# Startup schedule of the first FFN sublayer: order of the ada and weight loads, the second weight split, the context SiLU row and the shift matmuls across the SP, ACT, DVE and PE queues

A Trainium2 kernel in raw Bass, reviewed for correctness before it was run.

## The reference

~~~python
import jax, jax.numpy as jnp
from jax import lax
import numpy as np
D_MODEL = 1024
BATCH = 1
SEQ = 512
DEPTH = 2
GRID_W = 64
CTX_LEN = 256
D_MIX = D_MODEL
D_FOURIER = D_MIX // 2
FOURIER_GROUPS = 8
FOURIER_GW = D_FOURIER // FOURIER_GROUPS
D_MLSTM = D_MIX - D_FOURIER
MLSTM_HEADS = 4
MLSTM_HD = D_MLSTM // MLSTM_HEADS
N_GATE = 4 * MLSTM_HEADS
D_IN = D_FOURIER + 2 * D_MLSTM + N_GATE
CONV_K = 3
CHUNK = 128
D_FF = 2816
N_MOD = 9
FFN_RES = 0.5
EPS = 1e-6
kernel_name = "hybrid_fourier_mlstm_macaron_dit"
def rmsnorm(x, w):
    xf = x.astype(jnp.float32)
    y = xf * lax.rsqrt(jnp.mean(xf * xf, axis=-1, keepdims=True) + EPS)
    return (y * w.astype(jnp.float32)).astype(x.dtype)
def _mod(m, j):
    return m[..., 3 * j, :], m[..., 3 * j + 1, :], m[..., 3 * j + 2, :]
def _pre(x, nw, shift, scale):
    return rmsnorm(x, nw) * (1 + scale) + shift
def swiglu(h, w_in_ff, w_out_ff):
    gu = h @ w_in_ff
    g, u = gu[..., :D_FF], gu[..., D_FF:]
    return (jax.nn.silu(g) * u) @ w_out_ff
def _ffn_sublayer(x, mod, j, nw_pre, nw_post, w_in_ff, w_out_ff):
    shift, scale, gate = _mod(mod, j)
    y = swiglu(_pre(x, nw_pre, shift, scale), w_in_ff, w_out_ff)
    return x + FFN_RES * gate * rmsnorm(y, nw_post)
def fourier_mix(xf, w_fmix):
    b_, s_, _ = xf.shape
    xg = xf.astype(jnp.float32).reshape(b_, s_, FOURIER_GROUPS, FOURIER_GW)
    y = jnp.fft.fft2(xg, axes=(1, 3), norm="ortho").real.astype(xf.dtype)
    y = jnp.einsum("bsgc,gcd->bsgd", y, w_fmix)
    return y.reshape(b_, s_, D_FOURIER)
def grid_conv(x, w, b):
    b_, s_, c_ = x.shape
    rows = s_ // GRID_W
    img = x.reshape(b_, rows, GRID_W, c_)
    y = lax.conv_general_dilated(img, w[:, :, None, :].astype(x.dtype), (1, 1), "SAME",
                                 dimension_numbers=("NHWC", "HWIO", "NHWC"),
                                 feature_group_count=c_)
    return y.reshape(b_, s_, c_) + b
def seq_conv(x, w, b):
    c_ = x.shape[-1]
    y = lax.conv_general_dilated(x, w[:, None, :].astype(x.dtype), (1,), "SAME",
                                 dimension_numbers=("NWC", "WIO", "NWC"),
                                 feature_group_count=c_)
    return y + b
def _split_proj(u):
    xf = u[..., :D_FOURIER]
    xm = u[..., D_FOURIER:D_FOURIER + D_MLSTM]
    z = u[..., D_FOURIER + D_MLSTM:D_FOURIER + 2 * D_MLSTM]
    g = u[..., D_FOURIER + 2 * D_MLSTM:]
    return xf, xm, z, g
def _mlstm_inputs(xm, xconv, g, w_qkv, gate_b):
    b_, s_, _ = xm.shape
    heads = lambda t: t.reshape(b_, s_, MLSTM_HEADS, MLSTM_HD)
    q = jnp.einsum("bshd,hde->bhse", heads(xconv), w_qkv[0]).astype(jnp.float32)
    k = (jnp.einsum("bshd,hde->bhse", heads(xconv), w_qkv[1]) * MLSTM_HD ** -0.5).astype(jnp.float32)
    v = jnp.einsum("bshd,hde->bhse", heads(xm), w_qkv[2]).astype(jnp.float32)
    gp = g.astype(jnp.float32) + gate_b.reshape(-1).astype(jnp.float32)
    gp = jnp.transpose(gp.reshape(b_, s_, 4, MLSTM_HEADS), (2, 0, 3, 1))
    gates = (gp[0], jax.nn.log_sigmoid(gp[1]), gp[2], jax.nn.log_sigmoid(gp[3]))
    return q, k, v, gates
def _flip(t):
    return jnp.flip(t, axis=2)
def _chunk(t):
    return t.reshape(t.shape[:2] + (t.shape[2] // CHUNK, CHUNK) + t.shape[3:])
def mlstm_states(k, v, ig, lf, state0):
    kc, vc = _chunk(k), _chunk(v)
    igc, lfc = _chunk(ig), _chunk(lf)
    b = jnp.cumsum(lfc, axis=-1)
    b_tot = b[..., -1]
    a = b_tot[..., None] - b + igc
    m_loc = jnp.max(a, axis=-1)
    w = jnp.exp(a - m_loc[..., None])
    c_loc = jnp.einsum("bhcsd,bhcse->bhcde", vc * w[..., None], kc)
    n_loc = jnp.einsum("bhcs,bhcse->bhce", w, kc)
    def step(carry, xs):
        c_st, n_st, m_st = carry
        cl, nl, ml, bt = xs
        m_new = jnp.maximum(bt + m_st, ml)
        dec = jnp.exp(bt + m_st - m_new)
        inj = jnp.exp(ml - m_new)
        c_new = dec[..., None, None] * c_st + inj[..., None, None] * cl
        n_new = dec[..., None] * n_st + inj[..., None] * nl
        return (c_new, n_new, m_new), (c_st, n_st, m_st)
    xs = (jnp.moveaxis(c_loc, 2, 0), jnp.moveaxis(n_loc, 2, 0),
          jnp.moveaxis(m_loc, 2, 0), jnp.moveaxis(b_tot, 2, 0))
    final, prev = lax.scan(step, state0, xs)
    prev = tuple(jnp.moveaxis(t, 0, 2) for t in prev)
    return prev, final
def mlstm_outputs(q, k, v, ig, lf, prev):
    c_prev, n_prev, m_prev = prev
    qc, kc, vc = _chunk(q), _chunk(k), _chunk(v)
    igc, lfc = _chunk(ig), _chunk(lf)
    b = jnp.cumsum(lfc, axis=-1)
    log_inter = b + m_prev[..., None]
    log_intra = b[..., :, None] - b[..., None, :] + igc[..., None, :]
    scan_order = jnp.tril(jnp.ones((CHUNK, CHUNK), dtype=bool))
    log_intra = jnp.where(scan_order, log_intra, -jnp.inf)
    m_t = jnp.maximum(log_inter, jnp.max(log_intra, axis=-1))
    w_intra = jnp.exp(log_intra - m_t[..., None])
    w_inter = jnp.exp(log_inter - m_t)
    s = jnp.einsum("bhctd,bhcsd->bhcts", qc, kc) * w_intra
    num = (jnp.einsum("bhcts,bhcsd->bhctd", s, vc)
           + w_inter[..., None] * jnp.einsum("bhcde,bhcte->bhctd", c_prev, qc))
    den = jnp.sum(s, axis=-1) + w_inter * jnp.einsum("bhce,bhcte->bhct", n_prev, qc)
    h = num / jnp.maximum(jnp.abs(den), jnp.exp(-m_t))[..., None]
    return h.reshape(q.shape)
def _bidir_outputs(q, k, v, gates, prev_f, prev_b):
    i_f, f_f, i_b, f_b = gates
    h_f = mlstm_outputs(q, k, v, i_f, f_f, prev_f)
    h_b = mlstm_outputs(_flip(q), _flip(k), _flip(v), _flip(i_b), _flip(f_b), prev_b)
    return h_f + _flip(h_b)
def head_norm(h, w):
    mu = jnp.mean(h, axis=-1, keepdims=True)
    var = jnp.mean(jnp.square(h - mu), axis=-1, keepdims=True)
    hn = (h - mu) * lax.rsqrt(var + EPS)
    b_, _, s_, _ = h.shape
    hn = jnp.transpose(hn, (0, 2, 1, 3)).reshape(b_, s_, D_MLSTM)
    return hn * w.astype(jnp.float32)
def _combine(xf, h_sum, z, w_fmix, hn_w, w_out):
    yf = fourier_mix(xf, w_fmix)
    ym = head_norm(h_sum, hn_w).astype(z.dtype) * jax.nn.sigmoid(z)
    return jnp.concatenate([yf, ym], axis=-1) @ w_out
def setup_inputs(seed: int = 0) -> dict:
    key = jax.random.key(seed)
    ks = jax.random.split(key, 20)
    nrm = lambda k, shape, s: jax.random.normal(k, shape, jnp.float32) * s
    forget_bias = jnp.linspace(3.0, 6.0, MLSTM_HEADS, dtype=jnp.float32)
    gb = nrm(ks[14], (DEPTH, 4, MLSTM_HEADS), 0.1)
    gb = gb + jnp.stack([jnp.zeros_like(forget_bias), forget_bias,
                         jnp.zeros_like(forget_bias), forget_bias])[None]
    return {
        "x": nrm(ks[0], (BATCH, SEQ, D_MODEL), 1.0),
        "c": nrm(ks[1], (BATCH, D_MODEL), 1.0),
        "ctx": nrm(ks[2], (BATCH, CTX_LEN, D_MODEL), 1.0),
        "c_ctx": nrm(ks[3], (D_MODEL,), 1.0),
        "w_ada": nrm(ks[4], (DEPTH, D_MODEL, N_MOD * D_MODEL), 0.5 * D_MODEL ** -0.5),
        "b_ada": nrm(ks[5], (DEPTH, N_MOD * D_MODEL), 0.02),
        "norm_w": 1.0 + nrm(ks[6], (DEPTH, 6, D_MODEL), 0.05),
        "w_ff_in": nrm(ks[7], (DEPTH, 2, D_MODEL, 2 * D_FF), D_MODEL ** -0.5),
        "w_ff_out": nrm(ks[8], (DEPTH, 2, D_FF, D_MODEL), D_FF ** -0.5),
        "w_in": nrm(ks[9], (DEPTH, D_MODEL, D_IN), D_MODEL ** -0.5),
        "w_fmix": nrm(ks[10], (DEPTH, FOURIER_GROUPS, FOURIER_GW, FOURIER_GW), FOURIER_GW ** -0.5),
        "conv_w": nrm(ks[11], (DEPTH, CONV_K, CONV_K, D_MLSTM), (CONV_K * CONV_K) ** -0.5),
        "conv_b": nrm(ks[12], (DEPTH, D_MLSTM), 0.02),
        "w_qkv": nrm(ks[13], (DEPTH, 3, MLSTM_HEADS, MLSTM_HD, MLSTM_HD), MLSTM_HD ** -0.5),
        "gate_b": gb,
        "mlstm_norm_w": 1.0 + nrm(ks[15], (DEPTH, D_MLSTM), 0.05),
        "w_out": nrm(ks[16], (DEPTH, D_MIX, D_MODEL), D_MIX ** -0.5),
    }
def reference(x, c, ctx, c_ctx, w_ada, b_ada, norm_w, w_ff_in, w_ff_out, w_in, w_fmix,
              conv_w, conv_b, w_qkv, gate_b, mlstm_norm_w, w_out):
    b_ = x.shape[0]
    xl, xc = x, ctx
    zero = (jnp.zeros((b_, MLSTM_HEADS, MLSTM_HD, MLSTM_HD), jnp.float32),
            jnp.zeros((b_, MLSTM_HEADS, MLSTM_HD), jnp.float32),
            jnp.zeros((b_, MLSTM_HEADS), jnp.float32))
    for l in range(DEPTH):
        last = l == DEPTH - 1
        nw = norm_w[l]
        mod_l = (jax.nn.silu(c) @ w_ada[l] + b_ada[l]).reshape(b_, 1, N_MOD, D_MODEL)
        mod_c = (jax.nn.silu(c_ctx) @ w_ada[l] + b_ada[l]).reshape(N_MOD, D_MODEL)
        xl = _ffn_sublayer(xl, mod_l, 0, nw[0], nw[1], w_ff_in[l, 0], w_ff_out[l, 0])
        xc = _ffn_sublayer(xc, mod_c, 0, nw[0], nw[1], w_ff_in[l, 0], w_ff_out[l, 0])
        sh_l, sc_l, g_l = _mod(mod_l, 1)
        sh_c, sc_c, g_c = _mod(mod_c, 1)
        ul = _pre(xl, nw[2], sh_l, sc_l) @ w_in[l]
        uc = _pre(xc, nw[2], sh_c, sc_c) @ w_in[l]
        xf_l, xm_l, z_l, gp_l = _split_proj(ul)
        xf_c, xm_c, z_c, gp_c = _split_proj(uc)
        cv_l = jax.nn.silu(grid_conv(xm_l, conv_w[l], conv_b[l]))
        cv_c = jax.nn.silu(seq_conv(xm_c, conv_w[l, 1], conv_b[l]))
        q_l, k_l, v_l, gates_l = _mlstm_inputs(xm_l, cv_l, gp_l, w_qkv[l], gate_b[l])
        q_c, k_c, v_c, gates_c = _mlstm_inputs(xm_c, cv_c, gp_c, w_qkv[l], gate_b[l])
        prev_cf, st_f = mlstm_states(k_c, v_c, gates_c[0], gates_c[1], zero)
        prev_cb, st_b = mlstm_states(_flip(k_c), _flip(v_c), _flip(gates_c[2]),
                                     _flip(gates_c[3]), zero)
        prev_lf, _ = mlstm_states(k_l, v_l, gates_l[0], gates_l[1], st_f)
        prev_lb, _ = mlstm_states(_flip(k_l), _flip(v_l), _flip(gates_l[2]),
                                  _flip(gates_l[3]), st_b)
        h_l = _bidir_outputs(q_l, k_l, v_l, gates_l, prev_lf, prev_lb)
        y_l = _combine(xf_l, h_l, z_l, w_fmix[l], mlstm_norm_w[l], w_out[l])
        xl = xl + g_l * rmsnorm(y_l, nw[3])
        xl = _ffn_sublayer(xl, mod_l, 2, nw[4], nw[5], w_ff_in[l, 1], w_ff_out[l, 1])
        if not last:
            h_c = _bidir_outputs(q_c, k_c, v_c, gates_c, prev_cf, prev_cb)
            y_c = _combine(xf_c, h_c, z_c, w_fmix[l], mlstm_norm_w[l], w_out[l])
            xc = xc + g_c * rmsnorm(y_c, nw[3])
            xc = _ffn_sublayer(xc, mod_c, 2, nw[4], nw[5], w_ff_in[l, 1], w_ff_out[l, 1])
    return xl
_drawn_inputs = setup_inputs
def setup_inputs(seed=0):
    import zlib
    import numpy as np
    out = dict(_drawn_inputs(seed))
    spreads = {}
    factors = {'conv_b': 3.072, 'mlstm_norm_w': 4.469}
    for name, (base, spread) in spreads.items():
        noise = np.random.default_rng([zlib.crc32(name.encode()), seed]).standard_normal(out[name].shape)
        drawn = base * np.exp(spread * noise) if base else spread * noise
        out[name] = __import__('jax').numpy.asarray(drawn.astype(out[name].dtype))
    for name, factor in factors.items():
        out[name] = (out[name] * factor).astype(out[name].dtype)
    return out
~~~

## The kernel before

This version passed the check below.

Parts that the change does not touch are left out, as marked.

~~~python
from contextlib import ExitStack, contextmanager
import numpy as np
import concourse.bass as bass
from concourse import mybir
F32 = mybir.dt.float32
F32R = mybir.dt.float32r
BF16 = mybir.dt.bfloat16
ALU = mybir.AluOpType
ACT = mybir.ActivationFunctionType
AX_X = mybir.AxisListType.X
P = 128
D = 1024
KC = D // P
SEQ, CTX = 512, 256
TOK = SEQ + CTX
NT, NTL = TOK // P, SEQ // P
DEPTH = 2
D_FF = 2816
FC = D_FF // P
HEADS, HD = 4, 128
GW = 384
GT = GW // P
SLOT = 2048
HB = 512
EPS = 1e-6
NEG = -1e30
START = 1
HV = HD + 1
XN = 2 * KC * TOK
HG = FC * GW
A_H = XN
A_YS = A_H + 8 * GW
A_DUMMY = A_YS + 3 * D
A_XM = A_YS
A_QKVW = A_XM + HEADS * TOK
A_FW = A_QKVW + 12 * P
A_TRI = A_FW + 4 * P
A_DFTG = A_H + 2 * HG - 256
A_CONV = A_H + HG + 8 * GW
A_GATE = A_CONV + HEADS * TOK
A_DFT = 0
A_XAB = A_DFT + 4 * SEQ // 2 + 2 * CTX
A_HEAD = A_XAB + NT * P
HALVES = 9 * D // HB
UNITS_IN = {(0, 0): 4 * [2, 2, 2, 1] + [2, 2], (0, 2): 6 * [2, 1, 1], (1, 0): 4 * [2, 1] + 10 * [2]}
UNITS_OUT = {(0, 0): (range(10), (1, 3, 5, 7, 8, 9)), (0, 2): (range(10), (8, 9)), (1, 0): (range(10), (8, 9))}
LEAD = 4
ST = FC - LEAD
# ... lines 49 to 84 left out
SUBS = plan()
# ... lines 86 to 121 left out
def build(nc, x_in, w_ada0, w_ada_t, c_row_in, w_ff_in, w_ff_out, w_in, w_gates, w_out, w_qkv, cvec_in, gate_b_in,
          b_col_in, nw_col_in, nw_out_in, convw_in, convb_in, hn_w_in, fmix_in, dft_l_in, dft_c_in, dft_g_in, tri_in, x_out, gate_out_rows, nm_store, out):
    ctx = ExitStack()
    with ctx:
        def sb(name, shape, dt=F32):
            return ctx.enter_context(nc.sbuf_tensor(name, shape, dt))
        inner = ExitStack()
        t13 = inner.enter_context(nc.sbuf_tensor("t13", [P, 2, 2, KC // 2, GW], F32R))
# ... lines 130 to 132 left out
        xn_hi = inner.enter_context(nc.sbuf_tensor("xn_hi", [P, KC, TOK], F32R))
        xn_lo = inner.enter_context(nc.sbuf_tensor("xn_lo", [P, KC, TOK], F32R))
# ... lines 135 to 137 left out
        xT_first = inner.enter_context(nc.sbuf_tensor("xT_first", [P, KC, GW], F32))
# ... lines 139 to 143 left out
        w_sum = inner.enter_context(nc.sbuf_tensor("w_sum", [P, 2, 2, SLOT], F32))
# ... lines 145 to 148 left out
        junk = sb("junk", [P, D], BF16)
        silu_row = sb("silu_row", [P, 2, D])
        ada_col = sb("ada_col", [P, 4, 2])
        gate_row = sb("gate_row", [P, 2, D])
# ... lines 153 to 169 left out
        ps = ctx.enter_context(nc.psum_tensor("ps", [P, 8, 512], F32))
# ... lines 171 to 302 left out
        S = {}
        for name in (
            "c_in silu_one row_spread x_late mod_made mod_act early_consts consts pool_consts ada0_used dve_consts "
            "c_late shift_mm shift_read shift_sb shift_cols scale_one xT_sb first_mod first_act first_hi first_lo "
            "w_raw0 w_raw1 w_hi w_lo w_used "
            "ada_raw ada_used c_row silu_row fin_read gate_cols row_mm gate_sb gate_st silu_c "
            "silu h_done hj_hi hj_lo "
            "xs_out x_back t_f t_x t_hi t_lo s_add s_sum q_hi q_lo prod snap c11 c12 c22 silu11 "
# ... lines 311 to 315 left out
        ).split():
            S[name] = ctx.enter_context(nc.semaphore("s_" + name))
        S["shift_raw"] = [ctx.enter_context(nc.semaphore(f"s_shift_raw{i}")) for i in range(KC)]
        S["scale_raw"] = [ctx.enter_context(nc.semaphore(f"s_scale_raw{i}")) for i in range(KC)]
        S["x_first"] = [ctx.enter_context(nc.semaphore(f"s_x_first{i}")) for i in range(GT)]
        N_SLOTS = SUBS[-1]["slot"] + SUBS[-1]["in_slots"] + SUBS[-1]["k_slots"]
# ... lines 322 to 375 left out
        def mixer_act(act, sub, split_w, first_out, late_split, load_constants):
# ... lines 377 to 390 left out
            def conv_silu(h):
                act.wait_ge(S["conv"], 4 * m + h + 1)
                nc.scalar.activation(convT[:, h, :], convT[:, h, :], ACT.Silu).then_inc(S["conv_silu"], 1)
            def split(s):
                split_w(n0 + s, (n0 + s) % 2, KC * 16 if s == 2 else SLOT)
# ... lines 396 to 415 left out
            act.wait_ge(S["g_abs"], m + 1)
            nc.scalar.activation(g_abs, g_abs, ACT.Exp, scale=-1.0).then_inc(S["g_exp"], 1)
            act.wait_ge(S["g_exp"], m + 1)
            nc.scalar.activation(g_abs, g_abs, ACT.Ln, bias=ones[:, 0:1]).then_inc(S["g_ln"], 1)
# ... lines 420 to 442 left out
            for dst, src in ((dft_l, dft_l_in), (dft_c, dft_c_in)):
                act.dma_start(dst, src).then_inc(S["dft_in"], 16)
            def take(dst, src, scale, signal):
                nc.scalar.activation(dst, src, ACT.Copy, scale=scale).then_inc(S[signal], 1)
            def project(h, a):
                dst, b0 = ((qT, 2), (kT, 4), (ktok, 2), (vtok, 4))[a]
                act.wait_ge(S["qkv_mm"], 4 * (4 * m + h) + a + 1)
                for g in range(2):
# ... lines 451 to 454 left out
                    else:
                        to = dst[:, g * GT:(g + 1) * GT, 0:HD]
                        src = src.rearrange("p (t n) -> p t n", n=P)
                    ins = nc.scalar.activation(to, src, ACT.Copy, scale=float(HD) ** -0.5 if a in (1, 2) else 1.0)
                ins.then_inc(S["qkv_sb"], 1)
            def weights(h, d):
# ... lines 461 to 502 left out
        def mixer_dve(dve, own, sub, split_w, first_out):
# ... lines 504 to 511 left out
            def conv(h):
# ... lines 513 to 520 left out
                R, C = SEQ // 64, 64
# ... lines 522 to 911 left out
                inter(h, 1)
                intra(h, 1)
            pe.wait_ge(S["comb"], 2 * HEADS * (m + 1))
        @block.sync
        def _(sp):
            loop = plain_loop(sp)
            def load(n, par, src, width=SLOT, split=None):
                if not isinstance(n, int) or n >= 2:
                    sp.wait_ge(S["w_lo"], n - 1 + START)
                dst = raw[par][:, 0:width] if split is None else raw[par][:].rearrange("p (c n) -> p c n", c=split)
                sp.dma_start(dst, src).then_inc(S[f"w_raw{par}"], 16)
            def unit(count, half, u):
                l, h = divmod(half, HALVES)
                sp.wait_ge(S["ada_used"], 2 * count + START)
                src = w_ada_t[l].rearrange("(h u) p k -> u p h k", u=4)[u, :, h, :]
                sp.dma_start(acc[:].rearrange("p a n -> p (a n)"), src).then_inc(S["ada_raw"], 16)
            def shift(k):
                sp.dma_start(shift_unit(k), w_ada0[k]).then_inc(S["shift_raw"][k], 16)
            def scale(k):
                sp.dma_start(scale_unit(k), w_ada_t[0, KC + k]).then_inc(S["scale_raw"][k], 16)
            def load_x(tiles, name):
                for t in tiles:
                    sp.dma_start(x[:, t, :], x_in[t]).then_inc(S[name], 16)
            def maxima_rows(sub):
                m = sub["mix"]
                sp.wait_ge(S["nm_hi"], m + 1)
                sp.wait_ge(S["nm_lo"], m + 1)
                sp.dma_start(nm_store.rearrange("a r n -> r a n"), hj_all[0:64, :, 0, 0:P].bitcast(F32)).then_inc(S["nm_st"], 16)
                sp.wait_ge(S["nm_st"], 16 * (m + 1))
                sp.wait_ge(S["w_used"], 2 * (sub["slot"] + 7) + START)
                for a in range(2):
                    rows = nm_store[a].rearrange("(d k h) n -> d h k n", d=2, h=HEADS)
                    for d, k0, k1, t0 in ((0, 2, 6, 0), (0, 0, 2, 4), (1, 0, 6, 0)):
                        src = rows[d, :, k0:k1, :] if d == 0 else rows[d, :, k1 - 1::-1, :]
                        p0 = 8 * a + 4 * d
                        dst = xn_lo[p0:p0 + 4, KC - 1, t0 * P:(t0 + k1 - k0) * P].bitcast(F32).rearrange("p (k n) -> p k n", n=P)
                        sp.dma_start(dst, src).then_inc(S["nm_in"], 16)
            sp.dma_start(cvec[:], cvec_in).then_inc(S["c_in"], 16)
            shift(0)
            sp.dma_start(x[:, 0, :], x_in[0]).then_inc(S["x_first"][0], 16)
            shift(1)
            for t in range(1, GT):
                sp.dma_start(x[:, t, :], x_in[t]).then_inc(S["x_first"][t], 16)
            for dst, src in ((b_col[:], b_col_in), (nw_col[:], nw_col_in)):
                sp.dma_start(dst, src).then_inc(S["early_consts"], 16)
            shift(2)
            shift(3)
            scale(0)
            load(0, 0, w_ff_in[0, 0, 0])
            scale(1)
            sp.dma_start(silu_row[:, 1, :], c_row_in[:, 1, :].to_broadcast([P, D])).then_inc(S["c_late"], 16)
            scale(2)
            for k in range(4, KC):
                shift(k)
            scale(3)
            load(1, 1, w_ff_in[0, 0, 1])
            for k in range(4, KC):
                scale(k)
            load_x(range(GT, NT), "x_late")
            for dst, src in ((nw_out[:], nw_out_in), (convw[:], convw_in), (convb[:], convb_in), (hn_w[:], hn_w_in), (tri, tri_in), (gate_b[:], gate_b_in)):
                sp.dma_start(dst, src).then_inc(S["consts"], 16)
            for sub in SUBS:
                l, j, n0 = sub["l"], sub["j"], sub["slot"]
                par0 = n0 % 2
                if sub["kind"] == "ffn":
                    for k in range(LEAD):
                        if n0 + k > 1:
                            load(n0 + k, (par0 + k) % 2, w_ff_in[l, j // 2, k])
                    w = w_ff_out[l, j // 2].rearrange("(s c p) n -> s p c n", c=2, p=P)
                    ahead = range(LEAD, FC + LEAD)
                    load(n0 + LEAD, (par0 + LEAD) % 2, w_ff_in[l, j // 2, 0])
                    for k in ahead:
                        if k + 1 in ahead:
                            load(n0 + k + 1, (par0 + k + 1) % 2, w_ff_in[l, j // 2, k + 1 - LEAD])
                        if k == LEAD and sub["fast"] and sub["st"]:
                            sp.wait_ge(S["xs"], sub["xn"])
                            for t in range(NT):
                                sp.dma_start(x_out[t], x[:, t, :]).then_inc(S["xs_out"], 16)
                        if k == FC + LEAD - 1:
                            load(n0 + sub["in_slots"], (par0 + sub["in_slots"]) % 2, w[0], split=2)
                        if sub["fast"] and k >= 2 * LEAD:
                            for what in sub["units_in"][k - 2 * LEAD]:
                                unit(*what)
                else:
                    src = w_in[l].rearrange("(k p) n -> p k n", p=P)
                    for s in range(7):
                        if s == 2:
                            load(n0 + 2, par0, w_gates[l], KC * 16)
                        else:
                            c0 = (D // 2, 3 * D // 4, 0, 0, D // 4, D, 5 * D // 4)[s]
                            load(n0 + s, (par0 + s) % 2, src[:, :, c0:c0 + 256], split=KC)
                    w = w_out[l].rearrange("(s c p) n -> s p c n", c=2, p=P)
                for g in range(len(sub["groups"])):
                    pb = (n0 + sub["in_slots"] + g * sub["k_slots"]) % 2
                    held = None
                    for s, n, par, what, st in out_steps(sub, g, loop, 0):
                        if sub["kind"] == "mix" or g or not isinstance(s, int) or s:
                            load(n, (pb + par) % 2, w[s], split=2)
                        if sub["fast"] and g == 0 and isinstance(s, int) and s == 1:
                            sp.wait_ge(S["prod"], 6 * ST * (sub["st"] + 1) - 1)
                            if sub["st"]:
                                sp.wait_ge(S["xs_out"], 16 * NT * sub["st"])
                            for t in range(NT):
                                sp.dma_start(x[:, t, :], (x_out if sub["st"] else x_in)[t]).then_inc(S["x_back"], 16)
                        if sub["kind"] == "mix" and g == 0 and s == 1:
                            maxima_rows(sub)
                        if held is not None:
# ... lines 1019 to 1116 left out
        def _(act):
# ... lines 1118 to 1153 left out
            def prenorm_stat(xi, t, i):
                nc.scalar.activation(dummy, x[:, t, :], ACT.Square, scale=1.0 / 32,
                                     accum_out=stat[:, i, 3:4]).then_inc(S["act_ms2"], 1)
                act.wait_ge(S["act_ms2"], xi + 1)
                nc.scalar.activation(stat[:, i, 4:5], stat[:, i, 3:4], ACT.Sqrt, bias=eps[:, 0:1]).then_inc(S["std2"], 1)
            def prenorm_scale(xi, t, i):
                act.wait_ge(S["rs2"], xi + 1)
                nc.scalar.activation(ys(i), x[:, t, :], ACT.Copy, scale=stat[:, i, 5:6]).then_inc(S["xs"], 1)
            def prenorm_split(xi, t, b):
                act.wait_ge(S["modded"], xi + 1)
                nc.scalar.activation(xn_hi[:, :, t * P:(t + 1) * P], ps[:, b:b + 2, :].rearrange("p b (c w) -> p (b c) w", w=P),
                                     ACT.Copy).then_inc(S["xn_hi"], 1)
            def mean_square(yi, i, src):
                nc.scalar.activation(dummy, src, ACT.Square, scale=1.0 / 32, accum_out=stat[:, i, 0:1]).then_inc(S["y_sq"], 1)
                act.wait_ge(S["y_sq"], yi + 1)
                nc.scalar.activation(stat[:, i, 1:2], stat[:, i, 0:1], ACT.Sqrt, bias=eps[:, 0:1]).then_inc(S["std1"], 1)
# ... lines 1170 to 1201 left out
                if sub["kind"] == "mix":
                    act.wait_ge(S["xn_done"], sub["xn"])
                    act.dma_start(qkv_w, w_qkv[l].rearrange("a h d e -> d a h e")).then_inc(S["mix_const"], 16)
                    for dst, src in ((fmix_w, fmix_in[l]), (dft_g, dft_g_in), (tri, tri_in)):
                        act.dma_start(dst, src).then_inc(S["mix_const"], 16)
            def gate_store(sub, b):
                act.wait_ge(S["row_mm"], sub["gate"] + 1)
                if sub["fast"]:
                    act.wait_ge(S["h_done"], sub["proj"] + sub["in_slots"])
                if sub["y"]:
                    act.wait_ge(S["x_new"], sub["y"])
                rows = gate_row[0:2 * KC, 0, 0:P]
                nc.scalar.activation(rows, ps[0:2 * KC, b, 0:P], ACT.Copy).then_inc(S["gate_sb"], 1)
                act.wait_ge(S["gate_sb"], sub["gate"] + 1)
                act.dma_start(gate_out_rows, rows).then_inc(S["gate_st"], 16)
            def gate_load(sub):
                act.wait_ge(S["gate_st"], 16 * (sub["gate"] + 1))
                src = gate_out_rows.rearrange("(k s) p -> s k p", s=2)
                for s in range(2):
                    act.dma_start(gate_row[:, s, :].rearrange("q (k p) -> q k p", p=P), src[s:s + 1].to_broadcast([P, KC, P])).then_inc(S["gate_in"], 16)
            def first_out(sub):
                nb = sub["slot"] + sub["in_slots"]
                for c in range(2):
                    hj(sub, 0, c, 2 * nb + c, nb % 2 * 2 + c)
            act.dma_start(silu_row[0:1, 0], c_row_in[:, 0]).then_inc(S["c_row"], 16)
            act.wait_ge(S["c_in"], 16)
            nc.scalar.activation(silu_c[:], cvec[:], ACT.Silu).then_inc(S["silu_c"], 1)
            act.wait_ge(S["c_row"], 16)
            nc.scalar.activation(silu_row[0:1, 0], silu_row[0:1, 0], ACT.Silu).then_inc(S["silu_one"], 1)
            def turned_copy(t):
                act.wait_ge(S["xT"], t + 1)
                b = first_bank(t)
                nc.scalar.activation(xT_first[:, :, t * P:(t + 1) * P], ps[:, b:b + 2, :].rearrange("p b (c w) -> p (b c) w", w=P),
                                     ACT.Copy).then_inc(S["xT_sb"], 1)
            def first_stat(t):
                act.wait_ge(S["x_first"][t], 16)
                prenorm_stat(t, t, t)
            act.wait_ge(S["row_spread"], 1)
            nc.scalar.activation(silu_row[:, 0, :], psum_tile(1), ACT.Copy).then_inc(S["silu_row"], 1)
            act.wait_ge(S["pool_consts"], 2)
            first_stat(0)
            first_stat(1)
            prenorm_scale(0, 0, 0)
            first_stat(2)
            prenorm_scale(1, 1, 1)
            prenorm_scale(2, 2, 2)
            turned_copy(0)
            split_w(0, 0)
            turned_copy(1)
            turned_copy(2)
            act.wait_ge(S["c_late"], 16)
            nc.scalar.activation(silu_row[:, 1, :], silu_row[:, 1, :], ACT.Silu).then_inc(S["silu_row"], 1)
            act.wait_ge(S["xT_sb"], GT)
            for k in range(KC):
                act.wait_ge(S["first_mod"], k + 1)
                part = xT_first[:, k, :]
                nc.scalar.activation(part, part, ACT.Identity, scale=scale_col[:, k, 0:1], bias=m_shift[:, k, 0:1]).then_inc(S["first_act"], 1)
                act.wait_ge(S["first_act"], k + 1)
                nc.scalar.activation(xn_hi[:, k, 0:GW], part, ACT.Copy).then_inc(S["first_hi"], 1)
                if k == 2:
                    split_w(1, 1)
            def gate_silu(sub, k, n, f, s, groups):
                act.wait_ge(S["w_used"], n * 2 + 2 + START)
                for part in in_parts(sub, groups):
                    b, col, _, wd = part
                    ins = nc.scalar.activation(gate_out(sub, f, part), ps[:, s * 4 + b, col:col + wd], ACT.Silu)
                ins.then_inc(S["silu"], 1)
            def lead(prev, sub):
                n0, late = sub["slot"], sub["late"]
                par0, x0 = n0 % 2, sub["xn"] - late
                tiles = tiles_of(prev)[1] if prev else list(range(GT, NT))
                def stat_(i):
                    if prev and i < late:
                        act.wait_ge(S["x_new"], sub["y"] - late + i + 1)
                        prenorm_stat(x0 + i, tiles[i], i)
                def scale_(i):
                    if prev and i < late:
                        prenorm_scale(x0 + i, tiles[i], i)
                def split_(i):
                    if i < late:
                        prenorm_split(x0 + i, tiles[i], turn_bank((sub["l"], sub["j"]), i))
                if prev:
                    evacuate(prev, 1)
                split_w(n0 + 1, 1 - par0)
                stat_(0)
                stat_(1)
                scale_(0)
                scale_(1)
                gate_silu(sub, 0, n0, 0, 0, (0,))
                stat_(2)
                scale_(2)
                split_w(n0 + 2, par0)
                split_(0)
                split_(1)
                gate_silu(sub, 1, n0 + 1, 1, 1, (0,))
                split_w(n0 + 3, 1 - par0)
                split_(2)
                gate_silu(sub, 2, n0 + 2, 2, 0, (0,))
                split_w(n0 + 4, par0)
                gate_silu(sub, 3, n0 + 3, 3, 1, (0,))
            def late_turned(sub, i):
                act.wait_ge(S["xT"], GT + i + 1)
                act.wait_ge(S["mod_made"], 1 if i == 0 else 2)
                b = turn_bank((0, 0), i)
                for k in range(KC):
                    part = ps[:, b + k // 4, (k % 4) * P:(k % 4 + 1) * P]
                    s = 0 if i == 0 else 1
                    ins = nc.scalar.activation(part, part, ACT.Identity, scale=m_scale[:, k, s:s + 1], bias=m_shift[:, k, s:s + 1])
                ins.then_inc(S["mod_act"], 1)
                act.wait_ge(S["mod_act"], 1 if i == 0 else 2)
                act.sem_inc(S["modded"], 1)
# ... lines 1313 to 1342 left out
            def fast_in(sub):
# ... lines 1344 to 1367 left out
                for q, s in fast_steps(sub, loop, 0):
# ... lines 1369 to 1388 left out
                    act.wait_ge(S["c11"], tq + 1)
                    nc.scalar.activation(fast_tmp(sub, 2 * s), fast_tmp(sub, 2 * s), ACT.Silu).then_inc(S["silu11"], 1)
                    act.wait_ge(S["prod"], tq * 6 + 6)
                    if not last:
# ... lines 1393 to 1396 left out
                    act.wait_ge(S["c12"], tq + 1)
                    nc.scalar.activation(fast_tmp(sub, 2 * s + 1), fast_tmp(sub, 2 * s + 1), ACT.Silu).then_inc(S["silu"], 1)
                    if not last:
                        act.wait_ge(S["w_used"], n * 2 + 2 + START)
# ... lines 1401 to 1458 left out
        def _(dve):
# ... lines 1460 to 1476 left out
            def unit(count, half, u):
# ... lines 1478 to 1481 left out
                for s in range(n_streams):
                    dve.wait_ge(S["ada_used"], count * 2 + (s + START))
                    ins = nc.vector.scalar_tensor_tensor(out=junk[:], in0=acc[:].rearrange("p a n -> p (a n)"), scalar=1.0,
                                                         in1=silu_row[:, s, :], op0=ALU.mult, op1=ALU.mult,
                                                         accum_out=ada_col[:, u, s:s + 1])
                    ins.then_inc(S["ada_used"], 2 // n_streams)
# ... lines 1488 to 1568 left out
                    dve.wait_ge(S["x_new"], sub["y"] + g * sub["groups"][0])
                if sub["fast"]:
                    dve.wait_ge(S["x_back"], 16 * NT * (sub["st"] + 1))
                dve.wait_ge(S["gate_in"], 32 * (sub["gate"] + 1))
                for i in range(sub["groups"][g]):
                    residual(sub, g, i)
            def first_out(sub):
                nb = sub["slot"] + sub["in_slots"]
                for c in range(2):
                    hj(sub, 0, c, sub["hj"] + c, 2 * nb + c, nb % 2 * 2 + c)
            parts = []
            def scale_part(k, s):
                dve.wait_ge(S["scale_raw"][k], 16)
                if parts:
                    dve.wait_ge(S["ada0_used"], len(parts))
                parts.append((k, s))
                nc.vector.scalar_tensor_tensor(out=junk[:], in0=scale_unit(k), scalar=1.0, in1=silu_row[:, s, :], op0=ALU.mult,
                                               op1=ALU.mult, accum_out=scale_sum[:, k, s:s + 1]).then_inc(S["ada0_used"], 1)
            def first_low(k):
                dve.wait_ge(S["first_hi"], k + 1)
                nc.vector.tensor_tensor(xn_lo[:, k, 0:GW], xT_first[:, k, :], xn_hi[:, k, 0:GW].bitcast(F32), ALU.subtract).then_inc(S["first_lo"], 1)
            turned = set()
            def shift_rows(i):
                dve.wait_ge(S["shift_mm"], 4 * i + 4)
                nc.vector.tensor_copy(shift_sb[:, i, :], ps[0:2, 6 + i, :]).then_inc(S["shift_sb"], 1)
            def shift_cols(i):
                if i in turned:
                    return
                turned.add(i)
                dve.wait_ge(S["shift_cols"], i + 1)
                bias = b_col[:, 4 * i:4 * i + 4].unsqueeze(2).to_broadcast([P, 4, 2])
                nc.vector.tensor_tensor(m_shift[:, 4 * i:4 * i + 4, :], ps[:, 6 + i, 0:8].rearrange("p (c s) -> p c s", s=2), bias,
                                        ALU.add).then_inc(S["shift_read"], 1)
                dve.wait_ge(S["shift_read"], i + 1)
            dve.wait_ge(S["early_consts"], 16 * 2)
            nc.vector.tensor_scalar(scale_bias, b_col[:, KC:2 * KC], 1.0, None, ALU.add).then_inc(S["scale_one"], 1)
            for t in range(GT):
                prenorm_rs(t, t)
            dve.wait_ge(S["silu_row"], 1)
            dve.wait_ge(S["scale_one"], 1)
            shift_rows(0)
            for k in range(KC):
                scale_part(k, 0)
                dve.wait_ge(S["ada0_used"], len(parts))
                own.link(nc.vector.scalar_tensor_tensor(out=scale_col[:, k, 0:1], in0=scale_sum[:, k, 0:1], scalar=scale_bias[:, k:k + 1],
                                                        in1=nw_col[:, 0, 0, k:k + 1], op0=ALU.add, op1=ALU.mult))
                shift_cols(k // 4)
                dve.sem_inc(S["first_mod"], 1)
                if k:
                    first_low(k - 1)
                if k == 3:
                    shift_rows(1)
                    dve.wait_ge(S["silu_row"], 2)
                    scale_part(0, 1)
                    split_w(1, 1)
            first_low(KC - 1)
            nc.vector.tensor_copy(m_scale[:, :, 0:1], scale_col[:, :, 0:1]).then_inc(S["mod_made"], 1)
            dve.wait_ge(S["first_lo"], KC)
            for name in ("modded", "xn_hi", "xn_done"):
                dve.sem_inc(S[name], GT)
            def gate_mul(sub, k, f, s, groups):
                dve.wait_ge(S["silu"], k + (sub["proj"] + 1))
                for part in in_parts(sub, groups):
                    b, col, _, wd = part
                    hd = gate_out(sub, f, part)
                    ins = nc.vector.tensor_tensor(hd, hd, ps[:, s * 4 + b + 1, col:col + wd], ALU.mult)
                ins.then_inc(S["h_done"], 1)
            def lead(prev, sub):
                n0, late = sub["slot"], sub["late"]
                par0, x0 = n0 % 2, sub["xn"] - late
                tiles = tiles_of(prev)[1] if prev else list(range(GT, NT))
                def rs_(i):
                    if prev and i < late:
                        prenorm_rs(x0 + i, i)
                def mod_(i):
                    if i < late:
                        prenorm_mod(x0 + i, tiles[i], turn_bank((sub["l"], sub["j"]), i))
                def lo_(i):
                    if i < late:
                        prenorm_lo(x0 + i, tiles[i], turn_bank((sub["l"], sub["j"]), i))
                if prev:
                    evacuate(prev, 1)
                split_w(n0 + 1, 1 - par0)
                rs_(0)
                rs_(1)
                mod_(0)
                rs_(2)
                mod_(1)
                gate_mul(sub, 0, 0, 0, (0,))
                split_w(n0 + 2, par0)
                lo_(0)
                lo_(1)
                gate_mul(sub, 1, 1, 1, (0,))
                mod_(2)
                split_w(n0 + 3, 1 - par0)
                lo_(2)
                gate_mul(sub, 2, 2, 0, (0,))
                split_w(n0 + 4, par0)
                gate_mul(sub, 3, 3, 1, (0,))
            def first_lead(sub):
                bank = [turn_bank((0, 0), i) for i in range(GT)]
                scale_part(1, 1)
                prenorm_rs(GT, GT)
                scale_part(2, 1)
                prenorm_rs(GT + 1, GT + 1)
# ... lines 1674 to 1836 left out
        def _(pe):
# ... lines 1838 to 1917 left out
                h = 6 * sub["j"] + 4
                nc.tensor.transpose(ps[0:2 * KC, b, 0:P], vecs[:, h:h + 2].rearrange("p a c s -> p (a c s)"), ident[:]).then_inc(S["row_mm"], 1)
            def turn(xi, i, rows, b=6, before=0):
                pe.wait_ge(S["xs"], xi + 1)
                if xi > before:
                    pe.wait_ge(S["xn_done"], xi - before)
                if rows:
                    pe.wait_ge(S["gate_sb"], rows)
                for c in range(KC):
                    ins = nc.tensor.transpose(ps[:, b + c // 4, (c % 4) * P:(c % 4 + 1) * P], ys(i)[:, c * P:(c + 1) * P], ident[:])
                ins.then_inc(S["xT"], 1)
            pe.wait_ge(S["pool_consts"], 2)
            def shift(k):
                pe.wait_ge(S["shift_raw"][k], 16)
                w = shift_unit(k)
                for kc in range(KC):
                    ins = mm(ps[0:2, 6 + k // 4, k % 4 * P:(k % 4 + 1) * P], silu_c[:, kc, :], w[:, kc, :], start=(kc == 0), stop=(kc == KC - 1))
                ins.then_inc(S["shift_mm"], 1)
            def shift_turn(i):
                pe.wait_ge(S["shift_sb"], i + 1)
                for u in range(4):
                    ins = nc.tensor.transpose(ps[:, 6 + i, 2 * u:2 * u + 2], shift_sb[:, i, u * P:(u + 1) * P], ident[0:2, 0:2])
                ins.then_inc(S["shift_cols"], 1)
            def first_part(n, k):
                hi = w_hi[n][:].rearrange("p (c k n) -> p k c n", k=KC, c=2)
                lo = w_lo[n][:].rearrange("p (c k n) -> p k c n", k=KC, c=2)
                pe.wait_ge(S["first_lo"], k + 1)
                if k == 0:
                    pe.wait_ge(S["w_lo"], n + 1 + START)
                for c in range(2):
                    for i, (w, xx) in enumerate(((hi, xn_hi), (hi, xn_lo), (lo, xn_hi))):
                        ins = mm(ps[:, 4 * n + c, 0:GW], w[:, k, c, :], xx[:, k, 0:GW], start=(k == 0 and i == 0), stop=(k == KC - 1 and i == 2),
                                 skip_group_check=True)
                if k == KC - 1:
                    ins.then_inc(S["w_used"], 2)
            pe.wait_ge(S["silu_one"], 1)
            for hf in range(2):
                ins = mm(ps[:, 2 + hf, :], ones[0:1, 0:1].to_broadcast([1, P]), silu_row[0:1, 0, hf * HB:(hf + 1) * HB], start=True, stop=True)
            ins.then_inc(S["row_spread"], 1)
            pe.wait_ge(S["silu_c"], 1)
            shift(0)
            shift(1)
            turn(0, 0, 0, first_bank(0), 0)
            shift(2)
            turn(1, 1, 0, first_bank(1), 1)
            shift(3)
            shift_turn(0)
            pe.wait_ge(S["xT_sb"], 1)
            turn(2, 2, 0, first_bank(2), 2)
            for k in range(KC):
                if k < 4:
                    shift(k + 4)
                if k == 3:
                    shift_turn(1)
                first_part(0, k)
                if k > 3:
                    first_part(1, k - 4)
            for k in range(KC - 4, KC):
                first_part(1, k)
            def turn_late(sub, i):
                turn(sub["xn"] - sub["late"] + i, i if sub["y"] else GT + i, sub["gate"],
                     turn_bank((sub["l"], sub["j"]), i), min(i, 1))
            def banks_free(sub, k):
                if sub["y"]:
                    pe.wait_ge(S["gated"], sub["y"] - sub["late"] + min(k, sub["late"]))
            def first_lead(sub):
                turn_late(sub, 0)
                pe.wait_ge(S["h_done"], 1)
                project_in(sub, 2, 0, 0, (0,))
                turn_late(sub, 1)
                turn_late(sub, 2)
                pe.wait_ge(S["h_done"], 2)
                project_in(sub, 3, 1, 1, (0,))
                pe.wait_ge(S["xn_done"], sub["xn"])
            def lead(sub):
                n0, late, p0 = sub["slot"], sub["late"], sub["proj"]
                par0 = n0 % 2
                pe.wait_ge(S["xn_done"], sub["xn"] - late)
                banks_free(sub, 1)
                project_in(sub, n0, par0, 0, (0,))
                turn_late(sub, 0)
                if late > 1:
                    banks_free(sub, 2)
                    turn_late(sub, 1)
                banks_free(sub, late)
                project_in(sub, n0 + 1, 1 - par0, 1, (0,))
                if late > 2:
                    turn_late(sub, 2)
                pe.wait_ge(S["h_done"], p0 + 1)
                project_in(sub, n0 + 2, par0, 0, (0,))
                pe.wait_ge(S["h_done"], p0 + 2)
                project_in(sub, n0 + 3, 1 - par0, 1, (0,))
                pe.wait_ge(S["xn_done"], sub["xn"])
            for sub in SUBS:
                n0 = sub["slot"]
                par0 = n0 % 2
                if sub["kind"] == "ffn":
                    if sub["y"]:
                        lead(sub)
                    else:
                        first_lead(sub)
                    if sub["final"]:
                        gate_rows(sub, 2)
                    for k, n, f, s in tail_steps(sub):
                        pe.wait_ge(S["h_done"], k + (sub["proj"] - 1))
                        project_in(sub, n, (par0 + s) % 2, s, (1,))
                    if sub["final"]:
                        pe.wait_ge(S["gate_sb"], sub["gate"] + 1)
# ... lines 2026 to 2056 left out
def kernel(x, c, ctx, c_ctx, w_ada, b_ada, norm_w, w_ff_in, w_ff_out, w_in, w_fmix, conv_w, conv_b, w_qkv, gate_b,
# ... lines 2058 to 2088 left out
    arrays = {
# ... lines 2090 to 2092 left out
        "c_row_in": np.stack([np.asarray(c)[0], np.asarray(c_ctx)]).reshape(1, 2, D),
        "w_ff_in": np.ascontiguousarray(np.asarray(w_ff_in).reshape(DEPTH, 2, KC, P, 2, FC, P).transpose(0, 1, 5, 3, 4, 2, 6)
                                        ).reshape(DEPTH, 2, FC, P, SLOT),
        "w_ff_out": np.asarray(w_ff_out),
# ... lines 2097 to 2116 left out
    args = {k: nc.dram_tensor(k, a.shape, mybir.dt.from_np(a.dtype), kind="ExternalInput").ap() for k, a in arrays.items()}
    args["gate_out_rows"] = nc.dram_tensor("gate_out_rows", (2 * KC, P), F32, kind="Internal").ap()
    args["nm_store"] = nc.dram_tensor("nm_store", (2, 64, P), F32, kind="Internal").ap()
    args["x_out"] = nc.dram_tensor("x_out", (NT, P, D), F32, kind="Internal").ap()
    args["out"] = nc.dram_tensor("out", (NTL, P, D), F32, kind="ExternalOutput").ap()
# ... lines 2122 to 2125 left out
~~~

## The change

The change brings the second weight slot of the first feed-forward sublayer into use earlier, so that PE can start on slot 1 one column block sooner. Its load moves ahead in the SP queue, and both halves of its split move one step earlier on ACT and DVE. The context row of SiLU is put off until after the first modulated blocks, and its DMA moves later to match. On PE the remaining shift matmuls are spread around `first_part(0, k)`, and slot 1 now trails slot 0 by three blocks instead of four.

~~~diff
--- before.py
+++ after.py
@@ -958,15 +958,15 @@
             shift(3)
             scale(0)
             load(0, 0, w_ff_in[0, 0, 0])
             scale(1)
+            scale(2)
+            shift(4)
+            load(1, 1, w_ff_in[0, 0, 1])
+            for k in range(5, KC):
+                shift(k)
             sp.dma_start(silu_row[:, 1, :], c_row_in[:, 1, :].to_broadcast([P, D])).then_inc(S["c_late"], 16)
-            scale(2)
-            for k in range(4, KC):
-                shift(k)
-            scale(3)
-            load(1, 1, w_ff_in[0, 0, 1])
-            for k in range(4, KC):
+            for k in range(3, KC):
                 scale(k)
             load_x(range(GT, NT), "x_late")
             for dst, src in ((nw_out[:], nw_out_in), (convw[:], convw_in), (convb[:], convb_in), (hn_w[:], hn_w_in), (tri, tri_in), (gate_b[:], gate_b_in)):
                 sp.dma_start(dst, src).then_inc(S["consts"], 16)
@@ -1248,19 +1248,20 @@
             turned_copy(0)
             split_w(0, 0)
             turned_copy(1)
             turned_copy(2)
-            act.wait_ge(S["c_late"], 16)
-            nc.scalar.activation(silu_row[:, 1, :], silu_row[:, 1, :], ACT.Silu).then_inc(S["silu_row"], 1)
             act.wait_ge(S["xT_sb"], GT)
             for k in range(KC):
                 act.wait_ge(S["first_mod"], k + 1)
                 part = xT_first[:, k, :]
                 nc.scalar.activation(part, part, ACT.Identity, scale=scale_col[:, k, 0:1], bias=m_shift[:, k, 0:1]).then_inc(S["first_act"], 1)
                 act.wait_ge(S["first_act"], k + 1)
                 nc.scalar.activation(xn_hi[:, k, 0:GW], part, ACT.Copy).then_inc(S["first_hi"], 1)
+                if k == 1:
+                    split_w(1, 1)
                 if k == 2:
-                    split_w(1, 1)
+                    act.wait_ge(S["c_late"], 16)
+                    nc.scalar.activation(silu_row[:, 1, :], silu_row[:, 1, :], ACT.Silu).then_inc(S["silu_row"], 1)
             def gate_silu(sub, k, n, f, s, groups):
                 act.wait_ge(S["w_used"], n * 2 + 2 + START)
                 for part in in_parts(sub, groups):
                     b, col, _, wd = part
@@ -1615,13 +1616,13 @@
                 shift_cols(k // 4)
                 dve.sem_inc(S["first_mod"], 1)
                 if k:
                     first_low(k - 1)
-                if k == 3:
+                if k == 2:
+                    split_w(1, 1)
                     shift_rows(1)
                     dve.wait_ge(S["silu_row"], 2)
                     scale_part(0, 1)
-                    split_w(1, 1)
             first_low(KC - 1)
             nc.vector.tensor_copy(m_scale[:, :, 0:1], scale_col[:, :, 0:1]).then_inc(S["mod_made"], 1)
             dve.wait_ge(S["first_lo"], KC)
             for name in ("modded", "xn_hi", "xn_done"):
@@ -1964,16 +1965,18 @@
             shift_turn(0)
             pe.wait_ge(S["xT_sb"], 1)
             turn(2, 2, 0, first_bank(2), 2)
             for k in range(KC):
-                if k < 4:
+                if k < 3:
                     shift(k + 4)
+                else:
+                    first_part(1, k - 3)
                 if k == 3:
                     shift_turn(1)
                 first_part(0, k)
-                if k > 3:
-                    first_part(1, k - 4)
-            for k in range(KC - 4, KC):
+                if k == 2:
+                    shift(7)
+            for k in range(KC - 3, KC):
                 first_part(1, k)
             def turn_late(sub, i):
                 turn(sub["xn"] - sub["late"] + i, i if sub["y"] else GT + i, sub["gate"],
                      turn_bank((sub["l"], sub["j"]), i), min(i, 1))
~~~

## The check

The check is the build for the chip, then a run in the instruction-level simulator with its race detector on. The run must end, and the outputs must be finite and agree with the reference within bounds. The ways it can end:

A. it passes
B. a data race: two accesses to the same memory (SBUF, PSUM or DRAM) that nothing orders, a PSUM bank conflict among them
C. a semaphore race: a wait that different increments can meet, or an increment or clear that is not ordered with a wait and can change what the wait sees
D. deadlock or hang: instructions wait on each other for ever, whether the build finds the cycle, the simulator stops, or the run times out
E. NaN or inf turns up in an output or on the way
F. wrong values: finite, but they differ from the reference by more than the check allows
G. a read of memory that was never written or still holds another tile's data, or an access out of bounds
H. the build refuses the kernel: no space, an operand or instruction that the hardware rules do not allow, or a check of the builder such as low-precision accumulation
I. the chip stops the program with an error

## The review, before the run

**Least trusted place: the second shift group, between DVE and PE.** DVE waits in `shift_rows(1)` with `dve.wait_ge(S["shift_mm"], 4 * i + 4)`, which is 8 for i = 1. Each PE call of `shift(k)` adds one to `shift_mm`. All eight shifts, `shift(7)` included, must therefore be done before DVE goes on.

PE, new order:
- Before the loop, `shift(0)` to `shift(3)` bring `shift_mm` to 4.
- At k = 0, `shift(4)` brings it to 5. `first_part(0, 0)` needs `first_lo` ≥ 1.
- At k = 1, `shift(5)` brings it to 6. `first_part(0, 1)` needs `first_lo` ≥ 2.
- At k = 2, `shift(6)` brings it to 7. `first_part(0, 2)` then waits at `pe.wait_ge(S["first_lo"], k + 1)` for `first_lo` ≥ 3. Only after it comes `if k == 2: shift(7)`.

DVE, new order:
- At k = 0 there is no `first_low`.
- At k = 1, `first_low(0)` brings `first_lo` to 1.
- At k = 2, `first_low(1)` brings it to 2. The `if k == 2` block then runs `split_w(1, 1)` and `shift_rows(1)`, which waits for `shift_mm` ≥ 8.
- `first_low(2)`, the third increment of `first_lo`, comes only at k = 3, after that block.

PE therefore holds `shift_mm` at 7 and waits for `first_lo` = 3. DVE holds `first_lo` at 2 and waits for `shift_mm` = 8. Both queues run in order, and no other visible code increments either semaphore. The closing `dve.wait_ge(S["first_lo"], KC)` fits a count that starts at zero with one increment per `first_low`. This is a cycle that does not depend on timing.

The old order had no such cycle. DVE ran `shift_rows(1)` at k = 3, after `first_low(2)`. PE ran `shift(7)` at the top of k = 3, before `first_part(0, 3)`, and needed only `first_lo` ≥ 3. The change moved the DVE wait one trip earlier. Putting `shift(7)` before `first_part(0, 2)`, or leaving `shift_rows(1)` at k = 3, would break the cycle.

**ACT.** It takes `first_mod` 1 to 3, runs `split_w(1, 1)` after k = 1, and runs the context SiLU after k = 2. DVE raises `first_mod` to 3 before its block, so the wait `silu_row` ≥ 2 could be met. ACT then stops at `first_mod` ≥ 4, a consequence of DVE's stop.

**SP.** All eight shift loads, all eight scale loads, load 1 and `c_late` are still issued once each. `load` waits only for n ≥ 2, so the reordered DMAs cannot block at issue. The `shift_raw` and `scale_raw` semaphores are one per unit, and `w_raw1` and `c_late` are separate, so the new order confuses no count.

**Slot 0 weights.** The old version had to pass `first_part(0, 0)` before DVE's `split_w(1, 1)` could finish the k = 3 block. The `w_lo` threshold for slot 0 therefore does not hang on the moved split.

**PSUM.** Shift results use banks 6 and 7, slot 0 uses banks 0 and 1, and slot 1 uses banks 4 and 5. `first_part(1, 0)` now comes at k = 3, still behind `xT_sb` ≥ GT through `first_act`, `first_hi` and `first_lo`. `shift_turn(1)` rewrites bank 7 only after `shift_sb` ≥ 2.

**Accumulation.** Slot 1 still runs blocks 0 to 7 in order: 0 to 4 inside the loop, 5 to 7 after it. `start` and `stop` fall on the right matmuls.

**Shapes and numerics.** No operand, index or arithmetic changes.

Chances: A 2%, B 1%, C 1%, D 94%, E 0.5%, F 0.5%, G 0.5%, H 0.3%, I 0.2%.
Forecast: D.

## The result

The version failed with a semaphore race.

~~~text
SemaphoreRace: DVE (I-4054) increments semaphore 125:s_w_lo from 2 to 3 and is not ordered after SP (I-87)'s wait for it >= 2, which can be met by Pool (I-856) (incremented it to 2) and also by this update: on hardware the wait may pass after either.
~~~

## The repair

A later version passed the same check. Against the failing version:

~~~diff
--- before.py
+++ after.py
@@ -1612,22 +1612,22 @@
                 scale_part(k, 0)
                 dve.wait_ge(S["ada0_used"], len(parts))
                 own.link(nc.vector.scalar_tensor_tensor(out=scale_col[:, k, 0:1], in0=scale_sum[:, k, 0:1], scalar=scale_bias[:, k:k + 1],
                                                         in1=nw_col[:, 0, 0, k:k + 1], op0=ALU.add, op1=ALU.mult))
                 shift_cols(k // 4)
                 dve.sem_inc(S["first_mod"], 1)
                 if k:
                     first_low(k - 1)
                 if k == 2:
+                    dve.wait_ge(S["w_lo"], 1 + START)
                     split_w(1, 1)
+                if k == 3:
                     shift_rows(1)
-                    dve.wait_ge(S["silu_row"], 2)
-                    scale_part(0, 1)
             first_low(KC - 1)
             nc.vector.tensor_copy(m_scale[:, :, 0:1], scale_col[:, :, 0:1]).then_inc(S["mod_made"], 1)
             dve.wait_ge(S["first_lo"], KC)
             for name in ("modded", "xn_hi", "xn_done"):
                 dve.sem_inc(S[name], GT)
             def gate_mul(sub, k, f, s, groups):
                 dve.wait_ge(S["silu"], k + (sub["proj"] + 1))
                 for part in in_parts(sub, groups):
                     b, col, _, wd = part
@@ -1662,18 +1662,20 @@
                 gate_mul(sub, 1, 1, 1, (0,))
                 mod_(2)
                 split_w(n0 + 3, 1 - par0)
                 lo_(2)
                 gate_mul(sub, 2, 2, 0, (0,))
                 split_w(n0 + 4, par0)
                 gate_mul(sub, 3, 3, 1, (0,))
             def first_lead(sub):
                 bank = [turn_bank((0, 0), i) for i in range(GT)]
+                dve.wait_ge(S["silu_row"], 2)
+                scale_part(0, 1)
                 scale_part(1, 1)
                 prenorm_rs(GT, GT)
                 scale_part(2, 1)
                 prenorm_rs(GT + 1, GT + 1)
                 split_w(2, 0)
                 gate_mul(sub, 0, 0, 0, (0,))
                 gate_mul(sub, 1, 1, 1, (0,))
                 for k in range(3, 5):
                     scale_part(k, 1)
~~~

## Which parts matter

Each of these was run through the same check:

- only the part of the repair at lines 1621 to 1624 (from `split_w(1, 1)`) of the failing version: deadlocked ("DeadlockException: Deadlock detected! / simulate(): machine quiescent with 31 timeline(s) still parked — deadlock: /   core 0 I-1514: parked on SemWait { wait: SyncWait { sync_type: semaphore, id: 165, ant_name: Some("s_modded"), wait_mode: sem_ge_imm, wait_value: Some(5), wait_reg: None }, receive_overhead_ns: 8 }")
- only the part of the repair at lines 1671 to 1671 (from `scale_part(1, 1)`) of the failing version: failed with a semaphore race, as before

## Why

**The fault.** `w_lo` counts finished low halves of split weight slots, offset by `START = 1`. PE shows the scale: `first_part` waits with `pe.wait_ge(S["w_lo"], n + 1 + START)`, so slot 0 stands for 2 and slot 1 for 3. SP reuses a raw buffer with `sp.wait_ge(S["w_lo"], n - 1 + START)`. For `load(2, ...)` that is 2, meaning that slot 0's raw data has been consumed.

Two engines raise this count. The message names Pool for the step to 2 and DVE for the step from 2 to 3. Among the printed DVE lines the first split is `split_w(1, 1)`, so by elimination the DVE increment is slot 1's. The bodies of the split functions are left out.

A counter does not record who incremented it. If DVE finishes slot 1 before Pool finishes slot 0, DVE takes the count from 1 to 2. SP's wait, and PE's wait for slot 0, then pass while slot 0 is unfinished. In the simulated run Pool came first, but nothing forced that.

**What the change removed.** In the passing version DVE at k == 3 ran `shift_rows(1)` before `split_w(1, 1)`. `shift_rows(1)` waits for `shift_mm` ≥ 8, which needs PE's `shift(7)`. PE issued that after `first_part(0, 0)`, which waits for `w_lo` ≥ 2. So Pool's increment came before DVE's through PE.

The change moved `split_w(1, 1)` to k == 2 and above `shift_rows(1)`. The printed waits that DVE passes before it (`early_consts`, `silu_row` ≥ 1, `scale_one`, `shift_mm` ≥ 4, `scale_raw`, `ada0_used`, `shift_cols` ≥ 1, `shift_read`, `first_hi` ≥ 2) lead to DMAs, ACT, earlier PE work, the `pool_consts` count and DVE itself. In the printed lines none needs Pool's slot 0 half.

**The repair.** The part at lines 1621 to 1624 holds the cure. With it alone the race report is gone and the run deadlocks instead. The part at line 1671 alone still fails with the race.

Inside the first part, `dve.wait_ge(S["w_lo"], 1 + START)` is the line that removes the race. DVE cannot add slot 1's increment until the count is already 2, so only Pool can make that step. This is a real order, not a silenced check. The wait alone is not run.

The new `if k == 3:` before `shift_rows(1)` addresses another fault in the failing version. In code order at k = 2, PE stands at `first_part(0, 2)`, waiting for `first_lo` ≥ 3, with `shift(7)` behind it. DVE stands at `shift_rows(1)`, waiting for `shift_mm` ≥ 8, with `first_low(2)` in its next trip. PE waits for DVE's `first_low(2)`, and DVE waits for PE's `shift(7)`. The race was reported first: DVE's increment in `split_w(1, 1)` precedes `shift_rows(1)`. No run isolates this cycle.

Moving `dve.wait_ge(S["silu_row"], 2)` and `scale_part(0, 1)` into `first_lead` has nothing to do with the race. The move must be made whole. The run of the first part deleted those two lines without putting them back, and they are its only difference from the passing version. It parked on `s_modded` at 5. `modded` starts from `GT` = 3, so 5 is the second late tile, tile 4, the first context tile. That deadlock therefore comes from the missing context scale part and is not the PE and DVE cycle above. The exact broken link is in lines left out.

## On a chip

It can do harm on a chip: if DVE's slot 1 half finishes before Pool's slot 0 half, SP may load slot 2 over raw data that Pool may still be reading (the split bodies are left out), and PE may read an unfinished low half for slot 0. This rests on the code's shared counter and on the Trainium skill, "Trainium Architecture — The Big Picture", by which engines run in parallel and synchronise only through semaphores. No run shows the bad order occurring, and by the printed lines the program would in any case stop at the PE and DVE cycle.

## The review in hindsight

The forecast was D; the result is C. The step that stopped short is: "The old version had to pass `first_part(0, 0)` before DVE's `split_w(1, 1)` could finish the k = 3 block. The `w_lo` threshold for slot 0 therefore does not hang on the moved split."

The first sentence found the very path that ordered the two `w_lo` increments: `shift_rows(1)` stood before the split and waited on PE work behind the slot 0 wait. The second sentence asked only whether slot 0's threshold can be met without the moved split, which holds. It did not ask whether the moved split can now meet that threshold too. The diff puts `split_w(1, 1)` above `shift_rows(1)`, so the old order is gone and it can.

The SP check stopped at "`load` waits only for n ≥ 2" and never evaluated that threshold for n = 2, which is 2. Asking which increments could bring `w_lo` from 1 to 2 would have shown the second candidate, since the unchanged count depends on the order of slots.

The PE and DVE cycle follows from the printed lines, and the repair does move `shift_rows(1)` to k == 3. No run isolates it. It also stands behind the split in DVE's order, so the first failure had to be looked for earlier in the same block.

## What to carry to other kernels

When a step that increments a shared counter is moved above a wait, trace what that wait was ordering, including paths through a third engine. If several engines increment one semaphore, ask for each threshold whether a later slot's increment could arrive first and meet it. Where the order has been lost, make the later producer wait for the earlier count before it adds its own. When lines move between places, apply both halves of the move: here the half that only deleted them deadlocked.
